# A change to a kernel

A Trainium2 kernel in raw Bass. Each change is traced through the code before it is run; then its result is given, and at the end why.

## The inputs

From the reference program:

~~~python
D_MODEL = 1024
BATCH = 1
SEQ = 512
DEPTH = 1
DEC_BATCH = 1
DEC_SEQ = 64
PAST_LEN = 512
CHUNK = 64
SSM_WIDTH = D_MODEL
SSM_GROUP = 16
SSM_GROUPS = SSM_WIDTH // SSM_GROUP
SSM_STATE = 64
N_HEADS = 16
HEAD_DIM = 64
N_KV_HEADS = 4
Q_PER_KV = N_HEADS // N_KV_HEADS
ATT_WIDTH = N_HEADS * HEAD_DIM
KV_WIDTH = N_KV_HEADS * HEAD_DIM
WINDOW = 128
WIN_CHUNKS = WINDOW // CHUNK
N_MEM = 256
X_HEADS = 4
X_HEAD_DIM = D_MODEL // X_HEADS
X_WIDTH = X_HEADS * X_HEAD_DIM
D_FF = 4 * D_MODEL
EPS = 1e-6
NEG_INF = -1e30
OFF_Q = SSM_WIDTH
OFF_K = OFF_Q + ATT_WIDTH
OFF_V = OFF_K + KV_WIDTH
OFF_GS = OFF_V + KV_WIDTH
OFF_GA = OFF_GS + D_MODEL
IN_WIDTH = OFF_GA + D_MODEL
kernel_name = "hybrid_s5_swa_streaming_step"
~~~

The reference program's inputs, by name, type and shape:

~~~text
x_prompt: float32 [1, 512, 1024]
x_sample: float32 [1, 64, 1024]
mem_prompt: float32 [1, 256, 1024]
cache_win_k: float32 [1, 1, 128, 4, 64]
cache_win_v: float32 [1, 1, 128, 4, 64]
state_ssm_re: float32 [1, 1, 64, 64]
state_ssm_im: float32 [1, 1, 64, 64]
cache_mem_k: float32 [1, 1, 256, 4, 256]
cache_mem_v: float32 [1, 1, 256, 4, 256]
norm_mix_pre: float32 [1, 1024]
norm_mix_post: float32 [1, 1024]
w_in: float32 [1, 1024, 4608]
ssm_a_re: float32 [1, 64, 64]
ssm_a_im: float32 [1, 64, 64]
ssm_log_dt: float32 [1, 64]
ssm_b_re: float32 [1, 64, 64, 16]
ssm_b_im: float32 [1, 64, 64, 16]
ssm_c_re: float32 [1, 64, 16, 64]
ssm_c_im: float32 [1, 64, 16, 64]
ssm_d: float32 [1, 1024]
w_glu: float32 [1, 1024, 1024]
attn_sinks: float32 [1, 16]
p_ssm: float32 [1, 1024, 1024]
p_att: float32 [1, 1024, 1024]
w_out: float32 [1, 1024, 1024]
norm_x_pre: float32 [1, 1024]
norm_x_post: float32 [1, 1024]
norm_mem: float32 [1, 1024]
w_xq: float32 [1, 1024, 1024]
w_xk: float32 [1, 1024, 1024]
w_xv: float32 [1, 1024, 1024]
w_xo: float32 [1, 1024, 1024]
norm_ff_pre: float32 [1, 1024]
norm_ff_post: float32 [1, 1024]
w_ff1: float32 [1, 1024, 4096]
w_ff2: float32 [1, 4096, 1024]
~~~

## The kernel

This version passes the check below. Parts that the changes do not touch are left out, as marked.

~~~python
import math
from contextlib import ExitStack
import concourse.bass as bass
from concourse import mybir
F32 = mybir.dt.float32
F32R = mybir.dt.float32r
I32 = mybir.dt.int32
ACT = mybir.ActivationFunctionType
ALU = mybir.AluOpType
AX = mybir.AxisListType
P = 128
D = 1024
KT = D // P
TP, TS = 512, 64
TT = TP + TS
# ... lines 16 to 22 left out
SB = 4
NB = TT // SB
NBP = TP // SB
PB = 4
# ... lines 27 to 40 left out
class Chain:
    def __init__(self, eng, sem):
        self.eng, self.sem, self.base, self.k, self.i, self.per = eng, sem, 0, 0, None, 0
# ... lines 44 to 47 left out
    def enter(self, i, first, per):
        self.base += self.k - first * per
        self.k, self.i, self.per, self.first = 0, i, per, first
# ... lines 51 to 54 left out
def build(nc, a):
    ds = bass.ds
    ctx = ExitStack()
    with ctx:
        def at(off, name, shape, dt=F32):
            with ExitStack() as s:
                if off:
                    s.enter_context(nc.sbuf_tensor(f"below_{name}", [P, off // 4], F32))
                return s.enter_context(nc.sbuf_tensor(name, shape, dt))
# ... lines 64 to 68 left out
        S0 = Z0 + 20 * TT * 4
# ... lines 70 to 75 left out
        cidx = at(1376, "cidx", [P, NB])
        cmask = at(1952, "cmask", [P, NB])
# ... lines 78 to 94 left out
        wraw = [at(W0 + s * 4096, f"wraw{s}", [P, KT, P]) for s in range(2)] + [at(S0 + 32768, "wraw2", [P, KT, P])] + \
# ... lines 96 to 108 left out
        st5 = at(Q0 + 24576, "st5", [PAIRS, 5, P])
        vecs = at(Q0 + 27136, "vecs", [64, P])
        off = [S0]
        def nxt(name, shape, dt=F32):
            n = 4
            for s in shape[1:]:
                n *= s
            r = at(off[0], name, shape, dt)
            off[0] += (n + 31) // 32 * 32
            return r
        btab = nxt("btab", [P, 2, 16, PAIRS])
        ctab = nxt("ctab", [P, 2, PAIRS, 16])
        pw = nxt("pw", [P, 2, 5, PAIRS])
        xm = nxt("xm", [P, 2, SB, PB, 32])
        zm = [nxt("zm0", [P, 2, PB, SB + 1, 32])]
        gmix = at(S0 + 4096, "gmix", [P, D])
        dz = at(off[0], "dz", [P, 32, PAIRS])
        xt = nxt("xt", [P, 2, SB, P])
        toep = [nxt("toep0", [P, P])]
        rho = [nxt("rho0", [P, PB, NB])]
        prod = nxt("prod", [P, 2, PB, SB + 1, 16])
        braw = at(off[0], "braw", [PAIRS, 2, P, 16])
        rot = nxt("rot", [P, 4, PB, NB])
        hs = nxt("hs", [P, 2, PB, NB + 1])
        er, ei = ([nxt(f"{n}0", [P, PB, NB])] for n in ("er", "ei"))
        turns = nxt("turns", [P, PB, NB])
        assert off[0] <= S0 + 52700, off[0] - S0
        off[0] = X0
        zm.append(nxt("zm1", [P, 2, PB, SB + 1, 32]))
        zm.append(nxt("zm2", [P, 2, PB, SB + 1, 32]))
        toep.append(nxt("toep1", [P, P]))
        for n, l in (("rho", rho), ("er", er), ("ei", ei)):
            l.append(nxt(f"{n}1", [P, PB, NB]))
        assert off[0] <= A0
        fb = at(N0 + 4 * TT * 4, "fb", [P, 2, SB, PAIRS])
        npwi = at(N0 + 4 * TT * 4 + 1024, "npwi", [P, 5, PAIRS])
        thl = at(N0 + 4 * TT * 4 + 1664, "thl", [P, 3, PAIRS])
# ... lines 146 to 152 stand in the diff
        disti = at(N0 + 2 * TT * 4, "disti", [P, 192], I32)
        slope = at(4416, "slope", [P, 8])
        off[0] = S0
        cv = nxt("cv", [P, KV])
        ck = nxt("ck", [P, KV])
        ks = nxt("ks", [P, 2, 192])
        inv = nxt("inv", [P, 4, P])
        kout = nxt("kout", [P, 2, KV])
        fout = nxt("fout", [PAIRS, 4, P])
        pta = [nxt(f"pta{b}", [P, 8, P]) for b in range(2)]
        ptb = [nxt(f"ptb{b}", [P, 4, P]) for b in range(2)]
        rdenx = nxt("rdenx", [P, 8, HD])
        cidi = at(S0, "cidi", [P, NB], I32)
        m1 = at(Q0, "m1", [P, KT, TT])
        eH = at(X0, "eH", [P, KT, 4 * CH], F32R)
        bH = at(S0, "bH", [P, KT, TT], F32R)
        bL = at(S0 + KT * TT * 4, "bL", [P, KT, TT], F32R)
        gate = at(S0 + 36864, "gate", [P, 2, TT])
        gsig = at(S0 + 36864 + 2 * TT * 4, "gsig", [P, 2, TT])
        mmH = at(K0, "mmH", [P, KT, NMEM], F32R)
        mmL = at(S0 + 36864, "mmL", [P, KT, NMEM], F32R)
        memr = [at(X0 + i * 4096, f"memr{i}", [P, D]) for i in range(2)]
        memn = [at(X0 + 8192 + i * 4096, f"memn{i}", [P, D]) for i in range(2)]
        uH = at(S0, "uH", [P, KT, TT + TS], F32R)
        uL = at(S0 + KT * (TT + TS) * 4, "uL", [P, KT, TP], F32R)
        mk = at(S0, "mk", [P, 2, D])
        mv = at(S0 + 8192, "mv", [P, 2, D])
        mkT = at(S0 + 16384, "mkT", [P, KT, NMEM])
        smk = at(S0 + 24576, "smk", [P, 2, D])
        smkT = at(K0, "smkT", [P, KT, NMEM])
        smv = at(N0, "smv", [P, 2, D])
        xq = at(Z0, "xq", [P, KT, TT])
        mvH = at(S0 + 24576, "mvH", [P, 2, D], F32R)
        mvL = at(S0 + 8192, "mvL", [P, 2, D], F32R)
        pch = at(S0 + 40960, "pch", [P, 4, NMEM])
        pt_at = ((X0, X0 + 4096), (X0 + 8192, X0 + 12288), (S0 + 32768, S0 + 36864))
        ptH = [at(o[0], f"ptH{i}", [P, 2, TP], F32R) for i, o in enumerate(pt_at)]
        ptL = [at(o[1], f"ptL{i}", [P, 2, TP], F32R) for i, o in enumerate(pt_at)]
        pcs = at(S0, "pcs", [P, 2, NMEM])
        ptcs = at(S0 + 4096, "ptcs", [P, 2, 2, P])
        oT = at(Z0, "oT", [P, 4, D])
        xT = at(Q0, "xT", [P, 4, D])
        oh_w = at(X0 + 12288, "oh_w", [P, 2, 512])
        oh = at(S0 + 40960, "oh", [P, 2, 512])
        xh = at(S0 + 46080, "xh", [P, D])
        fH = at(A0, "fH", [P, KT, TT + TS], F32R)
        fL = at(A0 + KT * (TT + TS) * 4, "fL", [P, KT, TP], F32R)
        g1 = at(N0, "g1", [P, D])
        g2 = at(N0 + 4096, "g2", [P, D])
        g3 = at(X0, "g3", [P, D])
        g4 = at(X0 + 4096, "g4", [P, D])
        gff = at(S0 + 36864, "gff", [P, D])
        comb = at(Q0 + 8192, "comb", [P, 4, 4 * P])
        s_at = (X0, X0 + 9216, Z0 + 34816)
        sumH = [at(o, f"sumH{i}", [P, 4, HT], F32R) for i, o in enumerate(s_at)]
        sumL = [at(o + 4608, f"sumL{i}", [P, 4, HT], F32R) for i, o in enumerate(s_at)]
        stmp = at(Z0 + 34816 + 4608, "stmp", [P, 4, HT])
        p_1 = at(N0 + 9216, "p_1", [P, HT])
        p_16 = at(N0 + 10368, "p_16", [P, HT])
        p_165 = at(S0 + 50176, "p_165", [P, HT])
        ndump = [at(X0 + 8192, "ndump0", [P, D]), at(X0 + 12288, "ndump1", [P, D])]
        half_s = [[at(X0 + 16384, "h00", [P, 512]), at(S0 + 50176, "h01", [P, 512])],
                  [at(N0, "h10", [P, 512]), at(N0 + 2048, "h11", [P, 512])]]
        dump = at(S0, "dump", [P, 10, 512])
        s1 = at(N0, "s1", [P, 4, 512])
# ... lines 218 to 223 stand in the diff
        def early_slabs(half):
            return q4[:, :, 0:4, half * CH:half * CH + CH]
        def early(tile, half):
            return tile[:, :, 0:4 * CH].rearrange("p (r h) (n q) -> p h r n q", h=2, q=CH)[:, half]
        def late(tile, k):
            return tile[:, k, 4 * CH:].rearrange("p (n q) -> p n q", q=CH)
        Y0, T0 = 2 * NB, 3 * NB
        v_slot = [sp_[:, :, c * NB:(c + 1) * NB] for c in range(2)]
        y_slot = sp_[:, :, Y0:Y0 + NB]
        def by_time(ap):
            return ap.rearrange("p (s c) -> p c s", s=SB)
        def sem(name):
            return ctx.enter_context(nc.semaphore(name))
        x_loaded = [sem(f"x_loaded{i}") for i in range(5)]
        v_read = sem("v_read")
        vecs_loaded = sem("vecs_loaded")
        gmix_loaded = sem("gmix_loaded")
        st5_loaded = sem("st5_loaded")
        c_loaded = sem("c_loaded")
        b_loaded = sem("b_loaded")
        w_loaded = [sem(f"w_loaded{s}") for s in range(5)]
        gate_stored = [sem(f"gate_stored{s}") for s in range(2)]
        gate_loaded = [sem(f"gate_loaded{s}") for s in range(2)]
        cache_loaded = sem("cache_loaded")
        sink_loaded = sem("sink_loaded")
        mem_loaded = [sem(f"mem_loaded{s}") for s in range(2)]
        smk_loaded = sem("smk_loaded")
        smv_loaded = sem("smv_loaded")
        stored = sem("stored")
        state_stored = sem("state_stored")
        mem_stored = sem("mem_stored")
        wh_done = sem("wh_done")
        wl_done = sem("wl_done")
        gemm_done = sem("gemm_done")
        evac_act = sem("evac_act")
        evac_dve = sem("evac_dve")
        in_h = sem("in_h")
        in_l = sem("in_l")
        raw_ready = sem("raw_ready")
        const_ready = sem("const_ready")
        ones_ready = sem("ones_ready")
        dt_ready = sem("dt_ready")
        xr_ready = sem("xr_ready")
        xnt_ready = sem("xnt_ready")
        xnt_ps = sem("xnt_ps")
        xh_done = sem("xh_done")
        xl_done = sem("xl_done")
        g_ps = sem("g_ps")
        g_cp = sem("g_cp")
        st_ps = sem("st_ps")
        st_cp = sem("st_cp")
        disc_v = sem("disc_v")
        disc_a = sem("disc_a")
        coef_ready = sem("coef_ready")
        tab_ready = sem("tab_ready")
        x_tab = sem("x_tab")
# ... lines 280 to 285 stand in the diff
        trig_ready = sem("trig_ready")
        e_ready = sem("e_ready")
        v_ps = sem("v_ps")
        h_ready = sem("h_ready")
        y_ps = sem("y_ps")
        y_evac = sem("y_evac")
        gelu_done = sem("gelu_done")
        fin_ps = sem("fin_ps")
        fin_cp = sem("fin_cp")
        va_ps = sem("va_ps")
        va_cp = sem("va_cp")
        bias_ready = sem("bias_ready")
        dist_ready = sem("dist_ready")
        kx_ready = sem("kx_ready")
        s_ps = sem("s_ps")
        s_read = sem("s_read")
        m_ready = sem("m_ready")
        p_ready = sem("p_ready")
        es_ready = sem("es_ready")
        pt_ps = sem("pt_ps")
        pta_cp = sem("pta_cp")
        ptb_cp = sem("ptb_cp")
        o_ps = sem("o_ps")
        rden_ready = sem("rden_ready")
        rdenx_ready = sem("rdenx_ready")
        sc_cleared = sem("sc_cleared")
        inv_ps = sem("inv_ps")
        inv_cp = sem("inv_cp")
        att_done = sem("att_done")
        eh_ready = sem("eh_ready")
        el_ready = sem("el_ready")
        gsig_ready = sem("gsig_ready")
        mn_ready = sem("mn_ready")
        mm_ps = sem("mm_ps")
        mmh_done = sem("mmh_done")
        mml_done = sem("mml_done")
        memr_used = sem("memr_used")
        kvt_ps = sem("kvt_ps")
# ... lines 324 to 466 left out
        def _(sp):
# ... lines 468 to 591 left out
                    sp.dma_start(x2_away[:], xT[:]).then_inc(x2_stored, 16)
                for j in range(8):
                    c, i = j // 4, j % 4
                    t = T_FF + 8 + 16 * q + j
                    if q and j < 2:
                        sp.wait_ge(wl_done, operand_at(q, 2, "RB1"))
                        sp.wait_ge(comb_ready, comb_at(q, 2, "T4"))
                    else:
                        sp.wait_ge(wl_done, slot_free(t))
                    if q == QUARTERS - 1 and j == 4:
                        sp.wait_ge(wl_done, operand_at(q, 3, "T4"))
                        sp.dma_start(xT[:], x2_away[:]).then_inc(x2_back, 16)
                    sp.dma_start(wraw[j % 2][:].rearrange("p (k a) c -> p k (a c)", k=2),
                                 w_ff2[:, 8 * q + 2 * i:8 * q + 2 * i + 2, 512 * c:512 * c + 512]).then_inc(w_loaded[j % 2], 16)
            for u in range(4):
                if u == 1:
                    sp.wait_ge(yh_ready, 1)
                    sp.dma_start(a["y_sample"][0], oh[0:TS].rearrange("p c x -> p (c x)")).then_inc(stored, 16)
                for n, c in enumerate((slice(0, D),) if u < 3 else (slice(0, D // 2), slice(D // 2, D))):
                    sp.wait_ge(y_ready, u + 1 + n)
                    sp.dma_start(a["y_prompt"][0][u * P:(u + 1) * P, c], oT[:, u, c]).then_inc(stored, 16)
            sp.wait_ge(stored, 16 * 8)
            sp.wait_ge(state_stored, 16 * 8)
            sp.wait_ge(mem_stored, 16 * 2)
        @block.gpsimd
        def _(pool):
            seq = Chain(pool, pool_seq)
            g = nc.gpsimd
            g.iota(cidi[:, 0:NBP], pattern=[[1, NBP]], base=0, channel_multiplier=0)
            seq(g.iota(cidi[:, NBP:NB], pattern=[[1, NB - NBP]], base=0, channel_multiplier=0))
            seq(g.tensor_copy(cidx[:], cidi[:]))
            seq(g.tensor_scalar(cmask[:], cidx[:], 1.0, 0.0, ALU.min, ALU.add))
            seq(g.memset(ident[:], 0.0))
            g.affine_select(out=ident[:], in_=ident[:], compare_op=ALU.not_equal, fill=1.0, base=0,
                            pattern=[[-1, P]], channel_multiplier=1).then_inc(const_ready, 1)
            for j in range(2):
                r = slice(64 * j, 64 * j + 64)
                seq(g.iota(disti[r, :], pattern=[[-1, 192]], base=2 * CH, channel_multiplier=1))
# ... lines 630 to 635 stand in the diff
                return ap.unsqueeze(len(ap.shape)).broadcast_to(shape)
            def phase_args(m):
                sh = [P, PB, NB]
                th = bk(thl[:, 0, ds(PB * m, PB)], sh)
                tl = bk(thl[:, 1, ds(PB * m, PB)], sh)
                ci = cidx[:].unsqueeze(1).broadcast_to(sh)
                e0 = earg[:, 0].rearrange("p (j c) -> p j c", j=PB)
                e1 = earg[:, 1].rearrange("p (j c) -> p j c", j=PB)
                g.tensor_tensor(e1, ci, tl, ALU.mult)
                seq(g.tensor_tensor(e0, ci, th, ALU.mult))
                pool.wait_ge(turns_ready, m + 1)
                seq(g.tensor_tensor(e0, e0, turns[:], ALU.subtract))
                g.tensor_tensor(e0, e0, e1, ALU.add).then_inc(earg_ready, 1)
            def in_table(m):
                pool.wait_ge(tab_ps, m)
                sh = [P, PB, SB, 16]
                for c, (f0, f1, op) in enumerate(((0, 1, ALU.subtract), (1, 0, ALU.add))):
                    for i, (f, b) in enumerate(((f0, 0), (f1, 1))):
                        fa = fb[:, f, :, ds(PB * m, PB)].rearrange("p s j -> p j s").unsqueeze(3).broadcast_to(sh)
                        ba = btab[:, b, :, ds(PB * m, PB)].rearrange("p k j -> p j k").unsqueeze(2).broadcast_to(sh)
                        last = g.tensor_tensor(prod[:, i, :, 0:SB, :], fa, ba, ALU.mult)
                    seq(last)
                    for h in range(2):
                        r = slice(64 * h, 64 * h + 64)
                        seq(g.tensor_tensor(xm[r, c, :, :, 16 * h:16 * h + 16].rearrange("p s j k -> p j s k"), prod[r, 0, :, 0:SB, :],
                                            prod[r, 1, :, 0:SB, :], op))
            def out_table(m):
                if m >= 3:
                    pool.wait_ge(y_ps, m - 2)
                zb = zm[m % 3]
                sh = [P, PB, SB + 1, 16]
                sets = (((pw[:, 0], 0), (pw[:, 1], 1), ALU.subtract), ((npwi[:], 0), (pw[:, 0], 1), ALU.subtract))
                for c, (f0, f1, op) in enumerate(sets):
                    for i, (f, b) in enumerate((f0, f1)):
                        fa = f[:, :, ds(PB * m, PB)].rearrange("p s j -> p j s").unsqueeze(3).broadcast_to(sh)
                        ca = ctab[:, b, ds(PB * m, PB), :].unsqueeze(2).broadcast_to(sh)
                        last = g.tensor_tensor(prod[:, i], fa, ca, ALU.mult)
                    seq(last)
                    for h in range(2):
                        r = slice(64 * h, 64 * h + 64)
# ... lines 676 to 680 left out
            def e_table(m):
# ... lines 682 to 684 left out
                e0 = earg[:, 0].rearrange("p (j c) -> p j c", j=PB)
                e1 = earg[:, 1].rearrange("p (j c) -> p j c", j=PB)
# ... lines 687 to 693 left out
            for m in range(PAIRS // PB):
# ... lines 695 to 702 left out
            pool.wait_ge(evac_act, 20)
            pool.wait_ge(h_ready, 7)
            for half in range(2):
                there = slice(64 - 64 * half, 128 - 64 * half)
# ... lines 707 to 713 left out
            for half in range(2):
                there = slice(64 - 64 * half, 128 - 64 * half)
                g.tensor_copy(ksx[64 * half:64 * half + 64], ks[there]).then_inc(kx_ready, 1)
# ... lines 717 to 765 left out
        def _(act):
# ... lines 767 to 821 left out
            def evac_z(t, j):
                act.wait_ge(gemm_done, t + 1)
                if 8 <= t < 16:
# ... lines 825 to 827 left out
                    last.then_inc(evac_act, 1)
                elif t < 2:
                    u = z[:, t, :].rearrange("p (s c) -> p c s", s=SB)
                    s_.activation(u[:, 0:64], gp[:, t, 0:256].rearrange("p (c s) -> p c s", s=SB), ACT.Copy)
                    s_.activation(u[:, 64:NB], gp[:, 2 + t, 0:320].rearrange("p (c s) -> p c s", s=SB), ACT.Copy) \
                      .then_inc(evac_act, 1)
                elif t < 8:
                    s_.activation(z[:, t, :].rearrange("p (s h c) -> p h c s", s=SB, h=2),
                                  result(j).rearrange("p h (c s) -> p h c s", s=SB), ACT.Copy).then_inc(evac_act, 1)
                else:
                    s_.activation(halves(z[:, t, :]), result(j), ACT.Copy).then_inc(evac_act, 1)
            def whole_turns(m):
                act.wait_ge(earg_ready, m) if m else act.wait_ge(thl_ready, 1)
                for j in range(PB):
                    last = s_.activation(turns[:, j, :], cidx[:], ACT.Identity, bias=magic[:, 0:1],
                                         scale=thl[:, 0, PB * m + j:PB * m + j + 1])
                seq(last)
                s_.activation(turns[:], turns[:], ACT.Identity, bias=magic[:, 1:2]).then_inc(turns_ready, 1)
            def trig(m):
                act.wait_ge(earg_ready, m + 1)
                if m >= 2:
                    act.wait_ge(h_ready, m - 1)
                for j in range(PB):
                    s_.activation(rho[m % 2][:, j, :], cmask[:], ACT.Copy, scale=thl[:, 2, PB * m + j:PB * m + j + 1])
                seq(s_.activation(earg[:, 1], earg[:, 0], ACT.Abs))
                s_.activation(er[m % 2][:].rearrange("p j c -> p (j c)"), earg[:, 1], ACT.Sin, scale=-TWO_PI, bias=halfpi[:, 0:1])
                s_.activation(earg[:, 1], earg[:, 1], ACT.Sin, scale=-math.pi, bias=halfpi[:, 0:1])
                s_.activation(earg[:, 0], earg[:, 0], ACT.Sin, scale=math.pi).then_inc(trig_ready, 1)
            for t in range(8):
                split_h(t + AHEAD, t + AHEAD)
                if t == 0:
                    evac_z(0, 0)
                    evac_z(1, 1)
                    act.wait_ge(st_ps, 1)
                    s_.activation(dz[:, 0:5, :], sp_[:, 3, 0:160].rearrange("p (i r) -> p i r", i=5), ACT.Copy).then_inc(st_cp, 1)
                    act.wait_ge(g_ps, 1)
                    s_.activation(gains[:], sp_[:, 2, 0:64], ACT.Copy).then_inc(g_cp, 1)
                if t == 1:
                    act.wait_ge(st_ps, 2)
                    for c in range(2):
                        for q in range(2):
                            src = sp_[0:64, 2 * c + q, :].rearrange("p (r g k) -> p g r k", g=2, k=16)
                            for h in range(2):
                                last = s_.activation(ctab[64 * h:64 * h + 64, c, 16 * q:16 * q + 16, :], src[:, h], ACT.Copy)
                    last.then_inc(st_cp, 1)
                    act.wait_ge(st_cp, 2)
                    s_.activation(dz[:, 5], dz[:, 2], ACT.Exp).then_inc(disc_a, 1)
                if t == 2:
                    act.wait_ge(st_ps, 3)
                    s_.activation(btab[:].rearrange("p c k r -> p c (k r)"), sp_[:, 0:2, :], ACT.Copy).then_inc(st_cp, 1)
                    act.wait_ge(disc_v, 1)
                    s_.activation(dz[:, 10], dz[:, 6], ACT.Exp)
                    s_.activation(thl[:, 2], dz[:, 6], ACT.Exp, scale=4.0)
                    s_.activation(dz[:, 11], dz[:, 8], ACT.Sin, scale=0.5)
# ... lines 882 to 898 stand in the diff
                    act.wait_ge(gate_stored[j % 2], 8 * (n - j % 2))
                s_.activation(halves(sq[:, j % 2]), result(j), ACT.Copy).then_inc(evac_act, 1)
                act.wait_ge(evac_act, t + 1)
                act.dma_start(gates[ds(n, 1)].rearrange("o p c -> p (o c)"), sq[:, j % 2]).then_inc(gate_stored[j % 2], 16)
            def z_out(t):
                if t < 20:
                    evac_z(t, t)
                else:
                    evac_gate(t, t, t - 20)
            def ssm_step(m):
                for i, t in enumerate(SSM_SLABS[m]):
                    split_h(t + AHEAD, t + AHEAD)
                    z_out(t)
                    if i == 0 and m < 6:
                        whole_turns(m + 2)
                    if i == 1 and m < 7:
                        xt_copy(m + 1)
                if m < 6:
                    trig(m + 2)
            for t in range(8, 12):
                split_h(t + AHEAD, t + AHEAD)
                z_out(t)
                if t == 9:
                    xt_copy(0)
            trig(1)
            for m in range(7):
                ssm_step(m)
            def values(i):
                s_.activation(vp[:, 2 * i:2 * i + 2, :], sp_[:, 2 * (i % 2):2 * (i % 2) + 2, 0:KV], ACT.Copy)
            def by_half(ap):
                return ap.rearrange("p (h c) -> p h c", h=2)
# ... lines 930 to 935 stand in the diff
            act.wait_ge(h_ready, 8)
            values(0)
            values(1)
            s_.activation(by_half(kout[:, 0, :]), sp_[:, 0:2, KV:KV + P], ACT.Copy)
            s_.activation(ks[:, :, 0:128], sp_[:, 2:4, KV:KV + P], ACT.Copy).then_inc(va_cp, 1)
            z_out(b35)
            s_.activation(ks[:, :, 128:192], z[:, 16:18, TP:TT], ACT.Copy).then_inc(va_cp, 1)
            act.wait_ge(va_ps, 2)
            values(2)
            values(3)
            s_.activation(by_half(vp[:, 8, :]), sp_[:, 0:2, KV:KV + P], ACT.Copy)
            s_.activation(by_half(kout[0:TS, 1, :]), sp_[0:TS, 2:4, KV:KV + P], ACT.Copy)
            s_.activation(fout[:], sp_[0:PAIRS, :, KV + P:512], ACT.Copy).then_inc(va_cp, 1)
            split_h(c35 + AHEAD, c35 + AHEAD)
            z_out(c35)
            def soften(n, b, c0, half):
                if half == 0:
                    act.wait_ge(m_ready, n + 1)
                for i in range(4 * half, 4 * half + 4):
                    row = sc[b][:, i, :] if c0 < 128 else sc[b][:, i, 0:64] if i % 2 else sc[b][:, i, 128:192]
                    last = s_.activation(row, row, ACT.Exp, bias=negm[:, b, i:i + 1],
                                         accum_out=den[:, b, i:i + 1])
                if half:
                    last.then_inc(p_ready, 1)
                    s_.activation(esink[:, b, :], esink[:, b, :], ACT.Exp).then_inc(es_ready, 1)
            def band_step(n, b, wide=True, c0=0):
                for h in range(2):
                    if wide:
                        act.wait_ge(pt_ps, 2 * n + h + 1)
                        s_.activation(pta[b][:, 4 * h:4 * h + 4, :],
                                      sp_[:, 0, :].rearrange("p (i c) -> p i c", i=4), ACT.Copy).then_inc(pta_cp, 1)
                    if c0 is not None:
                        soften(n + 1, 1 - b, c0, h)
                act.wait_ge(inv_ps, n + 1)
                if not isinstance(n, int) or n:
                    act.wait_ge(att_done, n)
                s_.activation(inv[:].rearrange("p r c -> p (r c)"), sp_[:, 3, :], ACT.Copy).then_inc(inv_cp, 1)
# ... lines 973 to 979 left out
            def early_h(half):
                act.wait_ge(att_done, 4)
                act.wait_ge(y_ps, 8)
# ... lines 983 to 998 left out
            for j in range(8):
# ... lines 1000 to 1007 left out
                s_.activation(bH[:, j, :].rearrange("p (c s) -> p c s", s=SB), by_time(z[:, j, :]), ACT.Copy).then_inc(in_h, 1)
                if j:
                    gate_sig(j)
            for j in range(8):
                split_h(T_GLU + j + AHEAD, j + AHEAD)
                act.wait_ge(gemm_done, T_GLU + j + 1)
                s_.activation(halves(raw[:, j % 2]), result(j), ACT.Sigmoid).then_inc(evac_act, 1)
# ... lines 1015 to 1080 left out
            def evac_mem(n):
                act.wait_ge(gemm_done, T_XK + 4 * n + 4)
                dst = mk if n < 2 else mv
                for m in range(2):
                    s_.activation(dst[:, m, 512 * (n % 2):512 * (n % 2) + 512], KV_BANK[n][m], ACT.Copy).then_inc(evac_act, 1)
# ... lines 1086 to 1102 left out
            act.wait_ge(evac_act, ACT_BEFORE[T_XQ])
# ... lines 1104 to 1289 left out
        def _(dve):
# ... lines 1291 to 1325 left out
            def row_l(i):
                t0, n = tok[i]
                dve.wait_ge(xh_done, i + 1) if i < 4 else dve.wait_ge(in_h, KT)
                c = slice(t0, t0 + n)
# ... lines 1330 to 1353 left out
            for t in range(8):
# ... lines 1355 to 1396 left out
                if t == 4:
# ... lines 1398 to 1406 left out
                    for s in range(SB):
                        n = SB - 1 - s
# ... lines 1409 to 1423 left out
            def b4(ap, m):
                return ap[:, ds(PB * m, PB)].unsqueeze(2)
# ... lines 1426 to 1442 left out
            def scan_and_turn(m):
# ... lines 1444 to 1453 left out
                v.tensor_tensor(hs[:, 0, :, 1:NB + 1], rot[:, 0], rot[:, 2], ALU.subtract)
                v.scalar_tensor_tensor(rot[:, 1], rot[:, 1], 2.0, ei[b][:], ALU.mult, ALU.mult)
                seq(v.tensor_tensor(rot[:, 3], rot[:, 3], er[b][:], ALU.mult))
                seq(v.tensor_tensor(hs[:, 1, :, 1:NB + 1], rot[:, 1], rot[:, 3], ALU.add))
                v.tensor_copy(fin[:, :, PB * m:PB * m + PB, 0:1], hs[:, :, :, NBP:NBP + 1])
                seq(v.tensor_copy(fin[:, :, PB * m:PB * m + PB, 1:2], hs[:, :, :, NB:NB + 1]))
                v.tensor_copy(hs[:, :, :, NBP:NBP + 1], init[:, :, PB * m:PB * m + PB].unsqueeze(3)).then_inc(h_ready, 1)
            def y_out(m):
                dve.wait_ge(y_ps, m + 1)
                u = z[:, m, :].rearrange("p (s c) -> p s c", s=SB)
# ... lines 1464 to 1544 left out
            for j in range(8):
# ... lines 1546 to 1548 left out
                if j:
                    cut_l(bL[:, j, :].rearrange(natural, s=SB), by_time(z[:, j, :]), bH[:, j, :].rearrange(natural, s=SB))
# ... lines 1551 to 1555 left out
                if j == 0:
                    cut_l(bL[:, j, :].rearrange(natural, s=SB), by_time(z[:, j, :]), bH[:, j, :].rearrange(natural, s=SB))
            for j in range(8):
                split_l(T_GLU + j + AHEAD, j + AHEAD)
                dve.wait_ge(evac_act, ACT_BEFORE[T_GLU] + j + 1)
                dve.wait_ge(in_l, n_in[0])
                v.tensor_tensor(sq[:, j % 2].rearrange(natural, s=SB), raw[:, j % 2].rearrange(natural, s=SB), by_time(z[:, j, :]),
# ... lines 1563 to 1580 left out
            def mem_cut(i):
                dve.wait_ge(mmh_done, i + 1)
                for k in range(KT):
                    c = slice(i * P, (i + 1) * P)
# ... lines 1585 to 1766 left out
            def finish_unit(u, roots):
# ... lines 1768 to 1772 left out
                else:
# ... lines 1774 to 1776 left out
                    for c in ((slice(0, D),) if u < 3 else (slice(0, D // 2), slice(D // 2, D))):
# ... lines 1778 to 1901 left out
        def _(pe):
            mm = nc.tensor.matmul
            tr = nc.tensor.transpose
            def gemm(t, j, xh, xl, free, ready=None, cols=((0, HT), (HT, HT)), middle=None):
# ... lines 1906 to 1909 left out
                for k in range(KT):
# ... lines 1911 to 1914 left out
                    for w, y in ((wH[s], xh), (wH[s], xl), (wL[s], xh)):
                        for h, (c0, n) in enumerate(cols):
                            last = mm(gp[:, b + h, 0:n], w[:, k, :], y[:, k, c0:c0 + n],
# ... lines 1918 to 1920 left out
            def first_slabs(h):
                for t in range(2):
                    c0, n = ((0, 256), (256, 320))[h]
                    if h == 0 and t == 0:
                        for done, w, y in (((wh_done, 1), wH[0], aH), ((xl_done, 2), wH[0], aL), ((wl_done, 1), wL[0], aH)):
# ... lines 1926 to 1929 left out
                            for k in range(KT):
                                mm(gp[:, 0, 0:n], w[:, k, :], y[:, k, c0:c0 + n],
# ... lines 1932 to 1935 left out
                    for k in range(KT):
                        if h == 0 and k == 4:
                            turn_rows(3 + t)
                        for w, y in ((wH[t], aH), (wH[t], aL), (wL[t], aH)):
                            last = mm(gp[:, 2 * h + t, 0:n], w[:, k, :], y[:, k, c0:c0 + n],
# ... lines 1941 to 1952 left out
            def keep_busy(count):
                for i in range(count):
                    mm(gp[:, 1, 0:P], ones[:], ones[:], start=True, stop=True)
# ... lines 1956 to 1965 left out
            def z_slab(t, j, ready=None, middle=None):
                free = (evac_act, 2 if t == 2 else t - 1)
# ... lines 1968 to 1994 left out
            def table(m):
                pe.wait_ge(tab_ready, m + 1)
                if m == 0:
                    pe.wait_ge(st_cp, 3)
                else:
                    pe.wait_ge(v_read, m)
                    pe.wait_ge(toep_cp, m)
                    pe.wait_ge(y_evac, m)
                for c in range(2):
                    for q in range(SB):
                        i = SB * c + q
                        tr(sp_[:, i // 2, (i % 2) * P:(i % 2 + 1) * P], xm[:, c, q].rearrange("p j k -> p (j k)"), ident[:])
                for h in range(2):
                    for c in range(2):
                        for j in range(PB):
                            last = mm(sp_[32 * j:32 * j + 32, h, T0:T0 + 64], xm[:, c, SB - 1, j, :],
                                      zm[m % 3][:, c, j, 2 * h:2 * h + 2, :].rearrange("p s k -> p (s k)"),
                                      start=(c == 0), stop=(c == 1), tile_position=(0, 32 * j))
                last.then_inc(tab_ps, 1)
            def inputs(m):
                pe.wait_ge(xtab_cp, m + 1)
                pe.wait_ge(toep_cp, m + 1)
                pe.wait_ge(evac_act, 8)
                for c in range(2):
                    for q in range(SB):
                        for j in range(PB):
                            r = slice(32 * j, 32 * j + 32)
                            last = mm(sp_[:, j, c * NB:(c + 1) * NB], xt[r, c, q, :], z[r, m, q * NB:(q + 1) * NB],
                                      start=(q == 0), stop=(q == SB - 1), tile_position=(32 * j, 0))
                last.then_inc(v_ps, 1)
            def y(q, j):
                return sp_[32 * j:32 * j + 32, q, Y0:Y0 + NB]
            def from_states(m, first):
                for q in range(SB):
                    for c in range(2):
                        for j in range(PB):
                            last = mm(y(q, j), zm[m % 3][:, c, j, q + 1, :], hs[:, c, j, 0:NB], start=(c == 0 and first),
# ... lines 2032 to 2043 stand in the diff
                pe.wait_ge(v_read, m + 2)
                pe.wait_ge(y_evac, m + 1)
                from_states(m, True)
                from_inputs(m, False).then_inc(y_ps, 1)
            z_slab(8, 0)
            z_slab(9, 1)
            table(0)
            z_slab(10, 2)
            z_slab(11, 3)
            inputs(0)
            def band_scores(n, b, c0, keys):
                pe.wait_ge(kx_ready, 4 if n == 8 else 2)
                for kv in range(4):
                    if n >= 1 and kv in (0, 2):
                        pe.wait_ge(s_read, 2 * n - 1 + kv // 2)
                    for par in range(2):
                        r = slice(64 * par, 64 * par + 64)
                        i = 4 * par + kv
                        last = mm(gp[:, i // 2, (i % 2) * 192 + c0:(i % 2) * 192 + 192],
                                  q4[r, kv, n], keys(kv, par)[r], start=True, stop=True)
                last.then_inc(s_ps, 1)
            def first_scores():
                pe.wait_ge(kx_ready, 2)
                keys = k_keys(0, 128)
                for par in range(2):
                    pe.wait_ge(evac_act, T_PATT - 1 + par)
                    for kv in range(4):
                        r = slice(64 * par, 64 * par + 64)
                        i = 4 * par + kv
                        last = mm(gp[:, i // 2, (i % 2) * 192 + 128:(i % 2) * 192 + 192], q4[r, kv, 0], keys(kv, par)[r],
                                  start=True, stop=True)
                last.then_inc(s_ps, 1)
            def k_keys(n, c0):
                c = slice(CH * n - 2 * CH + c0, CH * n + CH)
                return lambda kv, par: (z[:, 16 + kv // 2, c] if kv % 2 == par else kx[:, kv // 2, c])
            def sample_keys(kv, par):
                return (ks if kv % 2 == par else ksx)[:, kv // 2, :]
# ... lines 2081 to 2100 left out
            def last_turns():
# ... lines 2102 to 2112 left out
                for h in range(2):
                    last = mm(sp_[TS:P, h, KV:KV + P], z[:, 18 + h, 0:CH], ident[:], start=True, stop=True, tile_position=(0, 64))
# ... lines 2115 to 2125 left out
            from_states(7, False).then_inc(y_ps, 1)
# ... lines 2127 to 2133 left out
            def keep_turning(count):
                for i in range(count):
                    mm(sp_[:, 3, 0:P], ones[:], ones[:], start=True, stop=True)
            def patt_half(j, h, part=slice(0, 2)):
# ... lines 2138 to 2142 left out
                for done, group in ((eh_ready if h == 0 else in_h, ((wH[j % 4], xh), (wL[j % 4], xh))),
# ... lines 2144 to 2146 left out
                    for k in range(KT):
                        if j == 0 and h == 1:
                            pe.wait_ge(done, IN_ATT + k + 1)
                        for w, y in group:
                            last = mm(dst, w[:, k, :], y[:, k, :], start=(k == 0 and w is wH[j % 4] and y is xh),
# ... lines 2152 to 2154 left out
            def band_step(n, b, wide, v_wide, v_narrow, scores, meanwhile=None):
# ... lines 2156 to 2179 left out
                for piece in (("wide",) if wide else ()) + ("narrow",):
# ... lines 2181 to 2184 left out
                    for kv in range(4):
                        c = slice(kv * HD, (kv + 1) * HD)
                        for par in range(2):
# ... lines 2188 to 2190 left out
                            if piece == "wide":
                                last = mm(dst, v_wide(c), pta[b][:, 2 * kv + par, :], tile_position=(0, 64 * par), **st)
                            else:
                                r = slice(64 * par, 64 * par + 64)
                                last = mm(dst, v_narrow(c, par), ptb[b][r, kv, :], tile_position=(64 * par, 64 * par), **st)
# ... lines 2196 to 2207 left out
            band_step(7, 1, True, v_pair(5), v_one(7), lambda: patt_half(0, 0, slice(0, 1)), lambda: patt_half(0, 0, slice(1, 2)))
            band_step(8, 0, True, lambda c: cv[:, c], v_one(8), lambda: patt_half(1, 0, slice(0, 1)), lambda: patt_half(1, 0, slice(1, 2)))
# ... lines 2210 to 2217 left out
            for j in range(8):
                free = (evac_dve, 8 + j - 1) if j < 2 else (evac_act, ACT_BEFORE[T_GLU] + j - 1)
                gemm(T_GLU + j, j, bH, bL, free, IN_Y if j == 0 else None)
            for j in range(8):
                free = (evac_act, ACT_BEFORE[T_PSSM] + j - 1) if j < 2 else (evac_dve, 8 + j - 1)
# ... lines 2223 to 2230 left out
            def by_token(dst, s, k, kk, u, yH=fH, yL=fL):
                if u == "h":
                    passes = [(yH[:, k, TP:TT + TS], w) for w in (wH[s], wL[s])]
                else:
                    c0 = slice(u * P, (u + 1) * P)
                    passes = [(yH[:, k, c0], wH[s]), (yH[:, k, c0], wL[s]), (yL[:, k, c0], wH[s])]
                for m, (y, w) in enumerate(passes):
                    wk = w[:].rearrange("p k c -> p (k c)")[:, 512 * kk:512 * kk + 512]
                    last = mm(dst, y, wk, start=(k == 0 and m == 0), stop=(k == KT - 1 and m == len(passes) - 1))
# ... lines 2240 to 2283 left out
            def key_turn(i):
                if i % 2 == 0:
                    pe.wait_ge(evac_act, ACT_BEFORE[T_XK] + i + 2)
# ... lines 2287 to 2295 left out
            for j in range(16):
                n, i = j // 4, j % 4
                pe.wait_ge(wl_done, T_XK + j + 1)
                if i == 0 and n >= 2:
                    pe.wait_ge(evac_act, ACT_BEFORE[T_XK] + 2 * (n - 1))
                for kk in range(2):
                    for m in range(2):
# ... lines 2303 to 2307 left out
                        k, c = 2 * i + kk, slice(m * P, (m + 1) * P)
                        for y, w in ((mmH, wH[i]), (mmH, wL[i]), (mmL, wH[i])):
                            last = mm(KV_BANK[n][m], y[:, k, c], w[:].rearrange("p k c -> p (k c)")[:, 512 * kk:512 * kk + 512],
# ... lines 2311 to 2327 left out
            def head_scores(h):
# ... lines 2329 to 2331 left out
                for i in range(4):
                    for d in range(2):
                        last = mm(sp_[:, i // 2, (i % 2) * NMEM:(i % 2 + 1) * NMEM], xq[:, 2 * h + d, i * P:(i + 1) * P],
                                  mkT[:, 2 * h + d, :], start=(d == 0), stop=(d == 1))
                last.then_inc(xs_ps, 1)
            def sample_scores():
                pe.wait_ge(smk_cp, 4)
                for i in range(2):
                    for d in range(2):
                        for par in range(2):
                            k = 2 * (2 * i + par) + d
                            last = mm(gp[64 * par:64 * par + 64, 2, i * NMEM:(i + 1) * NMEM], xq[:, k, TP:TT], smkT[:, k, :],
                                      start=(d == 0), stop=(d == 1), tile_position=(0, 64 * par), skip_group_check=True)
# ... lines 2345 to 2363 left out
            def head_mix(h):
# ... lines 2365 to 2370 left out
                for kk in range(2):
                    c = slice((2 * h + kk) * P, (2 * h + kk + 1) * P)
                    for m in range(2):
                        for w, y in ((mvH, ptH), (mvL, ptH), (mvH, ptL)):
                            last = mm(MIX_BANK[h][:, kk, :], w[:, m, c], y[h % 3][:, m, :], start=(m == 0 and w is mvH and y is ptH),
                                      stop=(m == 1 and y is ptL))
                last.then_inc(xo_ps, 1)
            def sample_mix():
# ... lines 2379 to 2381 left out
                for k in range(KT):
                    i, par = k // 4, k // 2 % 2
                    for m in range(2):
                        last = mm(gp[:, 2, k * TS:(k + 1) * TS], smv[:, m, k * P:(k + 1) * P], ptcs[:, i, m, par * TS:(par + 1) * TS],
# ... lines 2386 to 2388 left out
            for j in range(8):
                free = (evac_act, ACT_BEFORE[T_XQ] + 2 * (j - 1)) if j < 2 else (evac_dve, DVE_BEFORE[T_XQ] + j - 1)
# ... lines 2391 to 2438 left out
            def first_ff1(j, h, ks=range(KT)):
# ... lines 2440 to 2444 left out
                for n_done, (k, w, y) in enumerate(products):
                    if j == 0 and n_done == 2 * KT:
                        pe.wait_ge(bl_done, (7, 10)[h])
                    last = mm(d, w[:, k, :], y[:, k, c0:c0 + n], start=(n_done == 0 and ks[0] == 0),
# ... lines 2449 to 2471 left out
            def parts(q, j, ks):
                t = T_FF + 16 * q + j
                s, d = j % 4, PAIR[FF1_PAIR[q][j]]
                for k in ks:
                    for w, y in ((wH[s], bH), (wH[s], bL), (wL[s], bH)):
                        for h in range(2):
                            last = mm(d[:, h, 0:HT], w[:, k, :], y[:, k, h * HT:(h + 1) * HT],
# ... lines 2479 to 2493 left out
            def pair_products(q, p):
                lower = slice(0, HT)
                upper = slice(HT, TT)
# ... lines 2497 to 2500 left out
                for name in PRODUCTS:
# ... lines 2502 to 2518 left out
                    for k in range(4):
                        for w, y in ((wH[i], yH), (wH[i], yL), (wL[i], yH)):
                            last = mm(bank[name], w[:, k0 + k, :], y[:, kk + k, c],
# ... lines 2522 to 2582 left out
def kernel(**inputs):
# ... lines 2584 to 2588 left out
    for name in _INS:
        arr = np.ascontiguousarray(inputs[name])
        arrays[f"in_{name}"] = arr
        aps[name] = nc.dram_tensor(f"in_{name}", arr.shape, mybir.dt.from_np(arr.dtype), kind="ExternalInput").ap()
    for name, shape in _OUTS:
        aps[name] = nc.dram_tensor(f"out_{name}", shape, F32, kind="ExternalOutput").ap()
# ... lines 2595 to 2597 left out
~~~

## The check

Each version is built for the chip and then run in the instruction-level simulator with its race detector on. The run must end, and the outputs must be finite and agree with the reference within bounds. A version can fail by a data race, a semaphore race, a deadlock, NaN or inf, wrong values, a read of memory that it has not written, or a refusal by the build. The simulator fills memory that was never written with NaN and refuses most reads of bytes that still belong to an earlier tile.

## Change 1, to the kernel above

~~~diff
--- before.py
+++ after.py
@@ -146,7 +146,11 @@
         earg = raw
         sc = [at(A0 + b * 6144, f"sc{b}", [P, 8, 192]) for b in range(2)]
         kx = at(S0 + 42016, "kx", [P, 2, TT])
-        ksx = at(S0 + 48928, "ksx", [P, 2, 192])
+        ksx = at(S0 + 46624, "ksx", [P, 2, 192])
+        t2 = at(S0 + 48928, "t2", [P, PB, P])
+        u2x = at(S0 + 50976, "u2x", [P, 3, NB])
+        u2y = at(4480, "u2y", [P, NB])
+        u2 = [u2x[:, j, :] for j in range(3)] + [u2y[:]]
         vp = at(S0 + 26624, "vp", [P, 9, KV])
         bias = at(X0 + 10752, "bias", [P, 8, 192])
         dist = at(S0 + 52704, "dist", [P, 192])
@@ -218,6 +222,8 @@
         gp = ctx.enter_context(nc.psum_tensor("gp", [P, 4, 512], F32))
         sp_ = ctx.enter_context(nc.psum_tensor("sp", [P, 4, 512], F32))
         gates = nc.dram_tensor("gates_scratch", (16, P, TT), F32).ap()
+        u_away = nc.dram_tensor("u_scratch", (8, P, TT), F32).ap()
+        t_away = nc.dram_tensor("t_scratch", (8, P, P), F32).ap()
         x2_away = nc.dram_tensor("x2_scratch", (P, 4, D), F32).ap()
         def late_slab(k):
             return q4[:, k // 2, 4:9, (k % 2) * CH:(k % 2 + 1) * CH]
@@ -280,6 +286,8 @@
         tab_ps = sem("tab_ps")
         xtab_cp = sem("xtab_cp")
         toep_cp = sem("toep_cp")
+        away_stored = sem("away_stored")
+        turned_loaded = sem("turned_loaded")
         earg_ready = sem("earg_ready")
         turns_ready = sem("turns_ready")
         thl_ready = sem("thl_ready")
@@ -630,6 +638,7 @@
             g.tensor_copy(dist[:], disti[:]).then_inc(dist_ready, 1)
             pool.wait_ge(dist_ready, 1)
             g.memset(xm[:], 0.0)
+            g.memset(t2[:], 0.0)
             g.memset(zm[0][:], 0.0)
             seq(g.memset(fin[:], 0.0))
             def bk(ap, shape):
@@ -882,17 +891,35 @@
                     s_.activation(dz[:, 12], dz[:, 9], ACT.Sin, scale=-0.5, bias=halfpi[:, 0:1]).then_inc(disc_a, 1)
                 if t >= 2:
                     evac_z(t, t)
+                    act.wait_ge(evac_act, t + 1)
+                    act.dma_start(u_away[t], z[:, t, :]).then_inc(away_stored, 16)
+                if t in (2, 3):
+                    act.dma_start(u_away[t - 2], z[:, t - 2, :]).then_inc(away_stored, 16)
                 if t == 4:
                     whole_turns(0)
                 if t == 5:
                     trig(0)
             whole_turns(1)
+            def turned_loads(m):
+                if m:
+                    act.wait_ge(y_ps, m)
+                act.wait_ge(away_stored, 16 * (8 + m + 1))
+                for s in range(SB):
+                    r = slice(32 * s, 32 * s + 32)
+                    u = u_away[m, :, s * NB:(s + 1) * NB].rearrange("(j r) c -> r j c", r=32)
+                    act.dma_start(u2x[r], u[:, 0:3]).then_inc(turned_loaded, 16)
+                    act.dma_start(u2y[r], u[:, 3]).then_inc(turned_loaded, 16)
+                    act.dma_start(t2[r, :, 32 * s:P], t_away[m, :, 0:P - 32 * s].rearrange("(j r) k -> r j k", r=32)).then_inc(turned_loaded, 16)
             def xt_copy(m):
+                if m:
+                    turned_loads(m - 1)
                 act.wait_ge(tab_ps, m + 1)
                 s_.activation(xt[:].rearrange("p c (a s) q -> p (c a) (s q)", a=2), sp_[:, :, 0:2 * P], ACT.Copy).then_inc(xtab_cp, 1)
                 if m >= 2:
-                    act.wait_ge(y_ps, m - 1)
+                    act.wait_ge(away_stored, 16 * (8 + m))
                 s_.activation(toep[m % 2][:].rearrange("p (b c) -> p b c", b=2), sp_[:, 0:2, T0:T0 + 64], ACT.Copy).then_inc(toep_cp, 1)
+                act.wait_ge(toep_cp, m + 1)
+                act.dma_start(t_away[m], toep[m % 2][:]).then_inc(away_stored, 16)
             def evac_gate(t, j, n):
                 act.wait_ge(gemm_done, t + 1)
                 if not isinstance(n, int) or n >= 2:
@@ -930,6 +957,7 @@
             a35, b35, c35 = SSM_SLABS[7]
             split_h(a35 + AHEAD, a35 + AHEAD)
             z_out(a35)
+            turned_loads(7)
             split_h(b35 + AHEAD, b35 + AHEAD)
             act.wait_ge(va_ps, 1)
             act.wait_ge(kx_ready, 2)
@@ -2032,12 +2060,11 @@
                                       stop=(c == 1 and not first), tile_position=(0, 32 * j))
                 return last
             def from_inputs(m, first):
+                pe.wait_ge(turned_loaded, 16 * 12 * (m + 1))
                 for q in range(SB):
-                    for n in range(q + 1):
-                        for j in range(PB):
-                            r = slice(32 * j, 32 * j + 32)
-                            last = mm(y(q, j), toep[m % 2][r, 32 * n:32 * n + 32], z[r, m, (q - n) * NB:(q - n + 1) * NB],
-                                      start=(n == 0 and first), stop=(n == q and not first), tile_position=(32 * j, 32 * j))
+                    for j in range(PB):
+                        last = mm(y(q, j), t2[:, j, 32 * q:32 * q + 32], u2[j], start=first, stop=not first,
+                                  tile_position=(0, 32 * j))
                 return last
             def outputs(m):
                 pe.wait_ge(h_ready, m + 1)
~~~

### Trace

1. The hunks, in order.
- Allocation: `ksx` moves from S0+48928 to S0+46624; new `t2` [P,4,128] at S0+48928, `u2x` [P,3,NB] at S0+50976, `u2y` [P,NB] at 4480; NB = 576/4 = 144.
- DRAM scratch `u_away` (8,P,TT) and `t_away` (8,P,P).
- Semaphores `away_stored`, `turned_loaded`.
- Pool: `g.memset(t2[:], 0.0)` after the memset of `xm`.
- ScalarE: stores of `z[:, t, :]` to `u_away`; `turned_loads(m)` issues 12 loads into `u2x`, `u2y`, `t2`; `xt_copy` calls it, replaces its `y_ps` wait by an `away_stored` wait, and stores `toep` to `t_away[m]`.
- ScalarE: `turned_loads(7)` after `z_out(a35)`.
- PE: `from_inputs` waits on `turned_loaded` and runs full-height matmuls `t2` × `u2[j]` into `y(q, j)`, in `sp_` bank q.

2. Space. Do the new tiles overlap live data? `kx` ends at 42016 + 2·576·4 = 46624; `ksx` takes 1536 bytes, ending at 48160. `t2` spans 48928 to 50976; `u2x` takes 1728 bytes and ends at 52704, exactly where `dist` starts. The `nxt` chain from S0, with PAIRS = 32 (loop of 8 groups of PB = 4): btab 4096, ctab 4096, pw 1280, xm 4096, zm0 5120, xt 4096, toep 512, rho 2304, prod 2560, rot 9216, hs 4640, er 2304, ei 2304, turns 2304; the sum is 48928, the start of `t2`. `slope` at 4416 with 32 bytes ends at 4448; `u2y` spans 4480 to 5056. Most of the other low-offset allocations are in lines left out. Among printed lines no SSM tile overlaps.

3. `ksx` at its new place. It now covers 46624–48160, which is inside `turns` (46624–48928). `turns` is last written by `whole_turns(7)` (in `ssm_step(5)`) and last read by Pool in `phase_args(7)` after `turns_ready`. Pool writes `ksx` after `pool.wait_ge(h_ready, 7)` and its SSM loop; `phase_args` ends its `turns` read with `seq`. That `seq` on Pool closes the hand-over.

4. Stores to `u_away`. t = 2: `evac_z(2,2)`, then `act.wait_ge(evac_act, 3)`, then DMAs of `z[:,2]` and `z[:,0]`; t = 3: wait for 4, DMAs of `z[:,3]`, `z[:,1]`; t = 7: wait for 8. Each `evac_z` adds 1 on its last activation, on one engine, so 3 covers slabs 0 to 2. Eight DMAs give `away_stored` 128. The slot is later read by DVE in `y_out(m)` after `y_ps` ≥ m+1, which follows the loads, which follow the store: `z[:, m]` is safe from an early overwrite.

5. Counting `away_stored`. `xt_copy(0)` stores `t_away[0]`, total 144. `xt_copy(1)` calls `turned_loads(0)`, waiting for 16·9 = 144; only nine DMAs have been issued on it, all from ScalarE, so only full completion meets 144. `xt_copy(2)`: `turned_loads(1)` waits for 160 with ten issued; the later wait for 16·10 = 160 is the same value and covers `t_away[0]`, the last DMA reader of `toep[0]`. `turned_loads(7)` waits for 256 with sixteen issued. Every wait equals the full count issued, which the Trainium skill's DMA: Bandwidth & Descriptors page gives as the only value meaning all data landed. The removed `y_ps` wait guarded PE's read of `toep`; PE no longer reads it.

6. Counting `turned_loaded`. Twelve DMAs per group, 192 each; PE waits for 192, 768 at m = 3, 1536 at m = 7. Can group m+1's loads fill group m's count? They are issued after `act.wait_ge(y_ps, m+1)`, which `from_inputs(m)` itself raises for m ≤ 6. That wait also protects `t2` and `u2` from being reloaded under PE's reads.

7. Deadlock? `xt_copy(m)` now needs `y_ps` ≥ m−1, the value it needed before, only earlier than `xtab_cp`. `outputs(m-2)` waits on `v_read` ≥ m, which follows `inputs(m-1)`, needing `xt_copy(m-1)` only. `outputs(m)` needs `turned_loads(m)` from `xt_copy(m+1)`, and `v_read` ≥ m+2 already required that copy. For m = 7, `turned_loads(7)` waits for `y_ps` ≥ 7 ahead of `split_h(b35 + AHEAD)`; the PE order around it, lines 2081–2125, is left out. The printed lines form no cycle.

8. Values. Old: y(q,j) = Σ over n ≤ q of toep[32j+r, 32n+k]·z[32j+r, (q−n)NB+c]. New: `t2[32s+r, j, 32s+k'] = toep[32j+r, k']` and `u2[j][32s+r] = z[32j+r, s·NB+c]`. Column block q at row block s ≤ q is toep block q−s, so n = q−s matches. For s > q the columns lie below 32s, never loaded, and must hold the memset zeros. Shapes: lhsT [128,32], rhs [128,144], output 32 partitions at column tile 32j, as in `from_states`. With `first` False the group opened by `from_states(m, True)` accumulates once per (q,j); each j is its own quadrant. The arithmetic is equivalent.

9. Who orders the memset of `t2`? It carries no increment. Two lines later `seq(g.memset(fin[:], 0.0))` makes Pool wait on its own chain before it proceeds. Pool then builds the tables; PE's `table(0)` waits on `tab_ready`, raises `tab_ps`; ScalarE waits `tab_ps` ≥ 1 in `xt_copy(0)`, before the first load in `xt_copy(1)`. The increment of `tab_ready` sits in lines left out, but it must follow Pool's `in_table`/`out_table`, which come after that `seq`. The GPSIMD Engine Reference page of the Trainium skill says each core finishes its share of one instruction before it starts the next, so completion of the `fin` memset covers the `t2` memset. Both the loads and PE's reads of the zeros fall behind this chain.

10. Earlier owners of the bytes under `t2`. The old `ksx` lived there only later; `p_165` at S0+50176 belongs to the feed-forward phase, and `h01` there to the `w_out` projection. `wraw2` at S0+32768 ends at 36864. Allocations in lines 70–108 are partly left out. No printed tile is live there at the memset.

11. DMA legality. SBUF sides take partitions from dim 0 (`u2x[r]`, `t2[r, :, 32*s:P]`); the regrouping `(j r) c -> r j c` is on the DRAM side; last dims are contiguous, 576 bytes and 128–512 bytes; same dtype, no cast, so the ScalarE queue may issue them. Different s write disjoint partitions. `t_away[m]` is stored after `act.wait_ge(toep_cp, m + 1)`, so both halves of `toep` are complete.

12. PSUM. The new matmuls write the same `y` columns as before, all from row tile 0, which removes row-tile mixing. For m = 7, `from_inputs(7, True)` precedes `from_states(7, False)`, with start on each (q,j); the surrounding waits are unchanged and left out.

13. Weighing. No printed line gives a certain fault: counts are exact, values match, space fits to the byte. Residual risks lie in unseen lines: `u2y` at 4480 and the PE order at m = 7. The riskiest new access is the reload of `t2`/`u2` under PE's reads, closed by `act.wait_ge(y_ps, m)`. The version is forecast to pass.

Verdict before the run: it passes the check (chance of passing: 66 in 100).

### Result

The version passed the check.

## Why change 1 passed

A near version read memory that it had not written, or went out of bounds:

~~~text
RuntimeError: Attempt to read data for sbuf tensor u2_0 (id: 172) accessed memory that's potentially conflicting with
  - u2x (line 63, 
~~~

From that version to this one:

~~~diff
--- before.py
+++ after.py
@@ -149,6 +149,7 @@
         ksx = at(S0 + 46624, "ksx", [P, 2, 192])
         t2 = at(S0 + 48928, "t2", [P, PB, P])
-        u2 = [at(S0 + 50976 + j * NB * 4, f"u2_{j}", [P, NB]) for j in range(3)] + [at(4480, "u2_3", [P, NB])]
         u2x = at(S0 + 50976, "u2x", [P, 3, NB])
+        u2y = at(4480, "u2y", [P, NB])
+        u2 = [u2x[:, j, :] for j in range(3)] + [u2y[:]]
         vp = at(S0 + 26624, "vp", [P, 9, KV])
         bias = at(X0 + 10752, "bias", [P, 8, 192])
@@ -908,5 +909,5 @@
                     u = u_away[m, :, s * NB:(s + 1) * NB].rearrange("(j r) c -> r j c", r=32)
                     act.dma_start(u2x[r], u[:, 0:3]).then_inc(turned_loaded, 16)
-                    act.dma_start(u2[3][r], u[:, 3]).then_inc(turned_loaded, 16)
+                    act.dma_start(u2y[r], u[:, 3]).then_inc(turned_loaded, 16)
                     act.dma_start(t2[r, :, 32 * s:P], t_away[m, :, 0:P - 32 * s].rearrange("(j r) k -> r j k", r=32)).then_inc(turned_loaded, 16)
             def xt_copy(m):
@@ -2063,5 +2064,5 @@
                 for q in range(SB):
                     for j in range(PB):
-                        last = mm(y(q, j), t2[:, j, 32 * q:32 * q + 32], u2[j][:], start=first, stop=not first,
+                        last = mm(y(q, j), t2[:, j, 32 * q:32 * q + 32], u2[j], start=first, stop=not first,
                                   tile_position=(0, 32 * j))
                 return last
~~~

The weak place was the tensor name under which PE reads the regrouped inputs. `turned_loads` fills three column blocks through one tensor, `act.dma_start(u2x[r], u[:, 0:3])`, and `from_inputs` reads them as `u2[j]`. The line `u2 = [u2x[:, j, :] for j in range(3)] + [u2y[:]]` makes each operand a view of the tensor that the loads wrote, and `pe.wait_ge(turned_loaded, 16 * 12 * (m + 1))` orders the read after all twelve loads.

The near version declared `u2_0` to `u2_2` as separate tensors at `S0 + 50976 + j * NB * 4`, the same 1728 bytes as `u2x`. Its loads wrote `u2x`, and the matmul read `u2[j][:]`. The message names that pair: a read of `u2_0` conflicting with `u2x`. The rule comes from the check and the message: for most reads, the bytes must last have been written under the name of the tensor that is read. The addresses coincide, so the chip would likely have read the same values (not run).

The passing version overlays tiles too, but keeps the rule. `ksx` lies over `turns` and is written by `g.tensor_copy(ksx[...], ks[there])`. The columns of `t2` below `32 * s`, which no load touches, are written by `g.memset(t2[:], 0.0)`.

The trace in hindsight. Steps 5, 6, 8 and 9 decided it; the recount gives 48928, 52704, and waits of 144, 160, 256 and 192 to 1536. No step stated that `u2[j]` is a view of the loaded `u2x`, which is the line the near version's failure turns on. Step 13 ranked the reload of `t2` and `u2` as riskiest instead. Step 10 omitted `xh`, which spans S0+46080 to S0+50176 and overlaps `t2`. Steps 2 (PAIRS = 32, `u2y` at 4480), 7 (`v_read` increments), 9 (`tab_ready`) and 12 (`from_inputs(7, True)`) rested on left-out lines or inference. For the simulator, the pass settles the placement of `u2y` and the order at m = 7.

To carry over. When a change adds SBUF tensors at hand-chosen offsets, match each new read to a write under the same tensor name, including cells that only a memset covers. The simulator refuses most reads through a second tensor declared over the same bytes and not written under its own name, while it accepts a read through a slice of the written tensor.
